# A change to a kernel

A Trainium2 kernel in Tile for eight cores. Each change is traced through the code before it is run; then its result is given, and at the end why.

## The inputs

From the reference program:

~~~python
D_MODEL = 1024
BATCH = 1
SEQ = 1024
DEPTH = 1
PLE_DIM = 256
D_MIX = D_MODEL
GDN_HEADS = 4
GDN_DK = 128
GDN_DV = 128
GDN_QK_W = GDN_HEADS * GDN_DK
GDN_V_W = GDN_HEADS * GDN_DV
GDN_CONV = 4
GDN_CHUNK = 64
CONF_CH = D_MIX - GDN_V_W
CONF_WIDTH = 31
N_GROUPS = 8
EXPERTS_PER_GROUP = 8
N_EXPERTS = N_GROUPS * EXPERTS_PER_GROUP
TOP_K = 2
D_EXPERT = 256
MOE_BLOCK = 128
EPS = 1e-6
IN_COLS = 2 * GDN_QK_W + 2 * GDN_V_W + 2 * GDN_HEADS + 2 * CONF_CH
kernel_name = 'hybrid_gdn_conformer_hmoe_block'
_drawn_inputs = setup_float32
def setup_float32(seed: int = 0) -> dict:
    key = jax.random.key(0)
    ks = jax.random.split(key, 24)
    f32 = jnp.float32
    def nrm(k, shape, scale):
        return jax.random.normal(k, shape, f32) * scale
    def gain(k, shape):
        return 1.0 + 0.05 * jax.random.normal(k, shape, f32)
    dt = jnp.exp(jax.random.uniform(ks[5], (DEPTH, GDN_HEADS), f32, np.log(1e-3), np.log(1e-1)))
    return {
        'x': nrm(ks[0], (BATCH, SEQ, D_MODEL), 1.0),
        'p': nrm(ks[1], (DEPTH, BATCH, SEQ, PLE_DIM), 1.0),
        'g_mix': gain(ks[2], (DEPTH, D_MODEL)),
        'w_in': nrm(ks[3], (DEPTH, D_MODEL, IN_COLS), D_MODEL ** -0.5),
        'w_conv_qkv': nrm(ks[4], (DEPTH, GDN_CONV, 2 * GDN_QK_W + GDN_V_W), GDN_CONV ** -0.5),
        'a_log': jnp.log(jax.random.uniform(ks[6], (DEPTH, GDN_HEADS), f32, 1.0, 16.0)),
        'dt_bias': dt + jnp.log(-jnp.expm1(-dt)),
        'g_gdn_out': gain(ks[7], (DEPTH, GDN_DV)),
        'b_glu': nrm(ks[8], (DEPTH, 2 * CONF_CH), 0.02),
        'w_conv_dw': nrm(ks[9], (DEPTH, CONF_WIDTH, CONF_CH), CONF_WIDTH ** -0.5),
        'b_conv_dw': nrm(ks[10], (DEPTH, CONF_CH), 0.02),
        'ln_conv_g': gain(ks[11], (DEPTH, CONF_CH)),
        'ln_conv_b': nrm(ks[12], (DEPTH, CONF_CH), 0.02),
        'w_out': nrm(ks[13], (DEPTH, D_MIX, D_MODEL), D_MIX ** -0.5),
        'g_moe': gain(ks[14], (DEPTH, D_MODEL)),
        'w_group_router': nrm(ks[15], (DEPTH, D_MODEL, N_GROUPS), D_MODEL ** -0.5),
        'w_expert_router': nrm(ks[16], (DEPTH, D_MODEL, N_EXPERTS), D_MODEL ** -0.5),
        'w_up': nrm(ks[17], (DEPTH, N_EXPERTS, D_MODEL, 2 * D_EXPERT), D_MODEL ** -0.5),
        'w_down': nrm(ks[18], (DEPTH, N_EXPERTS, D_EXPERT, D_MODEL), D_EXPERT ** -0.5),
        'g_ple': gain(ks[19], (DEPTH, D_MODEL)),
        'w_ple_gate': nrm(ks[20], (DEPTH, D_MODEL, D_MODEL), D_MODEL ** -0.5),
        'w_ple_proj': nrm(ks[21], (DEPTH, PLE_DIM, D_MODEL), PLE_DIM ** -0.5),
        'g_final': gain(ks[22], (D_MODEL,)),
    }
def setup_float32(seed=0):
    import zlib
    import numpy as np
    out = dict(_drawn_inputs(seed))
    spreads = {}
    factors = {'b_glu': 3.714, 'ln_conv_b': 4.496, 'g_ple': 6.908}
    for name, (base, spread) in spreads.items():
        noise = np.random.default_rng([zlib.crc32(name.encode()), seed]).standard_normal(out[name].shape)
        drawn = base * np.exp(spread * noise) if base else spread * noise
        out[name] = __import__('jax').numpy.asarray(drawn.astype(out[name].dtype))
    for name, factor in factors.items():
        out[name] = (out[name] * factor).astype(out[name].dtype)
    return out
def setup_inputs():
    return {k: jnp.asarray(v).astype(jnp.bfloat16) for k, v in setup_float32(0).items()}
~~~

## The kernel

This version passes the check below. Parts that the changes do not touch are left out, as marked.

~~~python
import math
import concourse.bass as bass
from concourse import mybir
from concourse.masks import make_identity
from concourse.libnrt import PhysicalAddress, get_dma_mask_from_physical, logical_to_physical_core_id
A = mybir.AluOpType
F = mybir.ActivationFunctionType
X = mybir.AxisListType
f32 = mybir.dt.float32
bf = mybir.dt.bfloat16
u32 = mybir.dt.uint32
ALL = [list(range(8))]
EPS = 1e-6
CAP = 16
def input_shard_spec():
    h4 = ("core_a", "core_b")
    return {
        "w_conv_dw": (None, None, h4),
        "b_conv_dw": (None, h4),
    }
def kernel(tc, ins, outs):
    nc = tc.nc
    out = outs[0]
    V, S, G, T = nc.vector, nc.scalar, nc.gpsimd, nc.tensor
# ... lines 25 to 34 left out
    with P0c as P0, PSc as PS:
        def ps(tag="ps"):
            return PS.tile([128, 512], f32, name=tag, tag=tag, bufs=5 if tag == "ps" else 3)
        def psb(tag="ps"):
            return PS.tile([128, 1024], bf, name=tag + "b", tag=tag, bufs=5 if tag == "ps" else 3)
        def a2a(o, i, pat="R P S F -> S P R F", rep=False):
            with tc.collective(replica_groups=ALL, shared_outs=[o], sems=1) as cc:
                (recv,) = cc.sems
                if rep:
                    inc = cc.remote_dma_broadcast_einops(o, i, remote_sem=recv, repeat=pat)
                else:
                    inc = cc.remote_dma_broadcast_einops(o, i, remote_sem=recv, rearrange=pat)
                cc.wait_inc(recv, inc, acquire=[o])
        t = lambda n, s, d=bf: P0.tile(s, d, name=n)
# ... lines 49 to 72 left out
        q1 = lambda n, s, d=bf: P1.tile(s, d, name=n)
        f2 = lambda n: P1.tile([128, 512], f32, name=n, tag="f2", bufs=4)
        PEc = tc.sbuf_pool(name="pe", bufs=1, side="right")
        PE_ = PEc.__enter__()
        qe = lambda n, s, d=bf: PE_.tile(s, d, name=n)
        wo = q1("wo", [128, 8, 1024])
        xm = PE_.tile([128, 4, 1024], bf, name="xm", tag="xmdw")
# ... lines 80 to 93 left out
        def ldw(b):
            nc.sync.dma_start(out=wi[:, b, :, :], in_=wik[:, :, bass.ds(hd * 128 + cols[b], 128)])
# ... lines 96 to 128 left out
        def ldu(e):
            nc.sync.dma_start(out=wu[:, e], in_=wup[bass.ds(pid * 64 + 8 * e, 8)].rearrange("k p c -> p k c"))
        def sel(o, pat, op, base, cm, fill=0.0):
            G.affine_select(o, o, pattern=pat, compare_op=op, fill=fill, base=base, channel_multiplier=cm)
# ... lines 133 to 157 left out
        jk_ = lambda: P1.tile([128, 1024], bf, name="junk", tag="f2", bufs=4)
        def tr_x(src, P, c0, w):
            pt = psb()
            for k in range(8):
                T.transpose(pt[:, k * 128 : k * 128 + w], src[:, k * 128 : k * 128 + 128], ident[0:P, 0:P])
            V.tensor_tensor(
                n1[:, :, c0 : c0 + w],
                pt[:].rearrange("p (k t) -> p k t", k=8)[:, :, 0:w],
                gA[:, 0:8].unsqueeze(2).broadcast_to([128, 8, w]),
                A.mult,
            )
# ... lines 169 to 178 left out
        R = qe("R", [128, 544], f32)
# ... lines 180 to 219 left out
        kq = q1("kq", [128, 2, 512])
        kT, qT = kq[:, 0, :], kq[:, 1, :]
        vt = q1("vt", [128, 512])
        dq = qe("dq", [128, 12, 128])
        ba = q1("ba", [128, 4, 8], f32)
# ... lines 225 to 228 left out
        gt = P1.tile([128, 2, 4, 128], bf, name="gt", tag="f2", bufs=4)
# ... lines 230 to 233 left out
        LT = q1("LT", [128, 4, 128])
# ... lines 235 to 248 left out
        fz = lambda n: P1.tile([128, 512], f32, name=n, tag="fz", bufs=3)
        wu = t("wu", [128, 8, 8, 512])
        wd = [None]
        def ldu(e):
            nc.sync.dma_start(out=wu[:, e], in_=wup[bass.ds(pid * 64 + 8 * e, 8)].rearrange("k p c -> p k c"))
        def ldd(e):
            nc.sync.dma_start(out=wd[0][:, e], in_=wdn[bass.ds(pid * 16 + 2 * e, 2)].rearrange("k p c -> p k c"))
        def ldue(es, src):
            for e in es:
                G.tensor_copy(wu[0:1, e, 0, 0:1], src)
            for e in es:
                ldu(e)
# ... lines 261 to 265 left out
        AT = q1("AT", [128, 2, 4, 128])
# ... lines 267 to 271 left out
        Yt = q1("Yt", [128, 512])
        zs = q1("zs", [128, 512])
        Sin = q1("Sin", [128, 128])
        o2 = q1("o2", [128, 512])
# ... lines 276 to 283 left out
        with tc.manual_schedule(engines={mybir.EngineType.PE, mybir.EngineType.DVE, mybir.EngineType.Activation}):
            class Fill:
                def __init__(self):
                    self.items, self.pos, self.q, self.done = [], 0, [], set()
                def take(self, n):
                    while self.pos < len(self.items):
                        w, fn = self.items[self.pos]
                        if w and n <= 0:
                            return
                        n -= w
                        self.pos += 1
                        fn()
                def slot(self, n=1):
                    for _ in range(n):
                        if self.q:
                            name, fn = self.q.pop(0)
                            fn()
                            self.done.add(name)
                def need(self, name):
                    while name not in self.done:
                        if self.q:
                            self.slot()
                        else:
                            assert self.pos < len(self.items), name
                            self.take(1)
                def group(self, mms, parts, after=()):
                    def first(fn=mms[0][1]):
                        for x in after:
                            self.need(x)
                        fn()
                    self.items += [(mms[0][0], first)] + mms[1:]
                    self.items.append((0, lambda: self.q.extend(parts)))
            FL = Fill()
            def mm8(b, hf, tile):
                c = slice(272 * hf, 272 * hf + 272)
                def one(k):
                    if k == 0:
                        tile[0] = ps("pf" if b else "ps")
                    T.matmul(tile[0][:, 0:272], lhsT=wi[:, b, k, :], rhs=n1[:, k, c], start=(k == 0), stop=(k == 7))
                return [(1, lambda k=k: one(k)) for k in range(8)]
            def rawev(b, hf, tile):
                c = slice(272 * hf, 272 * hf + 272)
                return lambda: V.tensor_tensor(raw[:, b, c], tile[0][:, 0:272], R[:, c], A.mult)
            pcs = {}
            def conv4m(b, i):
                if i == 0:
                    pcs[b] = ps("pf" if b else "ps")
                db = [1, 0, 2][b]
                T.matmul(pcs[b][:], lhsT=dq[:, 3 * i + db, :], rhs=raw[:, b, 29 + i : 29 + i + 512], start=(i == 0), stop=(i == 3))
            ths = {}
            def conv4t(b):
                ths[b] = f2("th")
                S.activation(ths[b][:], pcs[b][:], F.Tanh, scale=0.5)
            def conv4v(b):
                dst = vt[:] if b == 2 else kq[:, b, :]
                V.scalar_tensor_tensor(dst, ths[b][:], 1.0, pcs[b][:], A.add, A.mult)
            pba = ps("pf")
            pwx = ps()
            def baproj(i):
                for k in range(8):
                    T.matmul(pba[:, 8 * i : 8 * i + 8], lhsT=n1[:, k, 32 + 128 * i : 160 + 128 * i], rhs=wba[:, k, :], start=(k == 0), stop=(k == 7))
            def warm(n, w=512):
                for _ in range(n):
                    T.matmul(pwx[:, 0:w], lhsT=ident[:], rhs=xm[:, 0, 0:w], start=True, stop=True)
            warm(2)
            baproj(0)
            baproj(1)
            pvq = psb()
            T.transpose(pvq[:, 0:20], vA[0:20, :], ident[0:20, 0:20])
            V.tensor_copy(gA[:, 8:20], pvq[:, 8:20])
            for db in (1, 2, 0):
                G.tensor_tensor(
                    dq[:].rearrange("p (i b) c -> p b i c", b=3)[:, db],
                    ident[:].unsqueeze(1).broadcast_to([128, 4, 128]),
                    gA[:, 8:20].rearrange("p (i b) -> p b i", b=3)[:, db].unsqueeze(2).broadcast_to([128, 4, 128]),
                    A.mult,
                )
            tk = [[None], [None]]
            for kind, fn in mm8(0, 0, tk[0]):
                fn()
            baproj(2)
            baproj(3)
            S.activation(al4[:], al4[:], F.Exp)
            S.activation(rs[:], ss[:], F.Ln, bias=epsc[:], scale=1.0 / 1024)
            S.activation(rs[:], rs[:], F.Exp, scale=-0.5)
            for i in range(2):
                S.activation(dR[:, i, :], ident[:], F.Copy, scale=rs[:, i : i + 1])
            V.tensor_tensor(rs[:, 4:5], rs[:, 4:5], jcol[:], A.mult)
            for i in (2, 3):
                V.tensor_scalar(dR[:, i, :], ident[:], rs[:, i : i + 1], None, A.mult)
            V.tensor_scalar(dRh[:], ident[0:32, 0:32], rs[0:32, 4:5], None, A.mult)
            pR, pRh = ps("pf"), ps("pf")
            for i in range(4):
                T.matmul(pR[:, 128 * i : 128 * i + 128], lhsT=onef[:], rhs=dR[:, i, :], start=True, stop=True)
            T.matmul(pRh[:, 0:32], lhsT=onef[0:32, :], rhs=dRh[:], start=True, stop=True)
            V.tensor_copy(sc[:, 20:21], dt4[:, bass.ds(vhd, 1)])
            V.tensor_copy(sc[:, 21:22], al4[:, bass.ds(vhd, 1)])
            V.tensor_tensor(ba[:], pba[:, 0:32].rearrange("p (i c) -> p i c", c=8), rs[:, 0:4].unsqueeze(2).broadcast_to([128, 4, 8]), A.mult)
            V.tensor_scalar(y.unsqueeze(2), ba[:, :, bass.ds(vhd + 4, 1)], sc[:, 20:21], None, A.add)
            V.scalar_tensor_tensor(ay, y, -1.0, y, A.mult, A.max)
            S.activation(ay, ay, F.Exp, scale=-1.0)
            S.activation(ay, ay, F.Ln, bias=1.0)
            S.activation(R[:, 32:544], pR[:], F.Copy)
            S.activation(R[:, 0:32], pRh[:, 0:32], F.Copy)
            S.preload_act_table_set("exp_and_others")
            V.tensor_copy(bet.unsqueeze(2), ba[:, :, bass.ds(vhd, 1)])
            for kind, fn in mm8(0, 1, tk[1]):
                fn()
            V.scalar_tensor_tensor(g, y, 0.0, ay, A.max, A.add)
            V.tensor_scalar(g, g, sc[:, 21:22], -1.0, A.mult, A.mult)
            V.tensor_copy(gb[:, 0], g)
            V.tensor_tensor(gl[:], g, gb[:, 0], A.subtract)
            V.tensor_copy(gb[:, 1], gl[:])
            rawev(0, 0, tk[0])()
            rawev(0, 1, tk[1])()
            S.activation(bet, bet, F.Tanh, scale=0.5)
            for i in range(4):
                V.tensor_scalar(gt[:, 0, i, :], tri[:], g[:, i : i + 1], None, A.mult)
                V.tensor_scalar(gt[:, 1, i, :], tri[:], gl[:, i : i + 1], None, A.mult)
            pg = ps()
            for a in range(2):
                for x_, mk in enumerate((tri[:], sbd[:], hsel[:, 0, :], hsel[:, 1, :])):
                    T.matmul(pg[:, 4 * x_ : 4 * x_ + 4], lhsT=mk, rhs=gb[:, a], start=(a == 0 and x_ == 0), stop=(a == 1 and x_ == 3), skip_group_check=True)
            S.activation(eg, pg[:, 0:16], F.Exp)
            tiles = {n: [None] for n in ("v1", "v0", "g1", "g0", "u1", "u0", "q1", "q0", "z")}
            tg, tu, zt = {}, {}, {}
            def z_one(k):
                if k == 0:
                    tiles["z"][0] = ps("pf")
                T.matmul(tiles["z"][0][:], lhsT=wi[:, 5, k, :], rhs=n1[:, k, 32:544], start=(k == 0), stop=(k == 7))
            def z_a():
                zt["r"] = fz("zr")
                V.tensor_tensor(zt["r"][:], tiles["z"][0][:], R[:, 32:544], A.mult)
            def z_b():
                zt["t"] = fz("tz")
                S.activation(zt["t"][:], zt["r"][:], F.Tanh, scale=0.5)
            def z_c():
                V.scalar_tensor_tensor(zs[:], zt["t"][:], 1.0, zt["r"][:], A.add, A.mult)
            def g_a(hf):
                tg[hf] = fz("tg")
                V.tensor_tensor(tg[hf][:, 0:272], tiles["g%d" % hf][0][:, 0:272], R[:, 272 * hf : 272 * hf + 272], A.mult)
            def g_b(hf):
                S.activation(tg[hf][:, 0:272], tg[hf][:, 0:272], F.Tanh, scale=0.5, bias=bgh)
                G.tensor_scalar(tg[hf][:, 0:272], tg[hf][:, 0:272], 1.0, None, A.add)
            def u_a(hf):
                tu[hf] = fz("tu")
                V.tensor_tensor(tu[hf][:, 0:272], tiles["u%d" % hf][0][:, 0:272], R[:, 272 * hf : 272 * hf + 272], A.mult)
            def u_b(hf):
                c = slice(272 * hf, 272 * hf + 272)
                V.scalar_tensor_tensor(u[:, c], tu[hf][:, 0:272], bu, tg[hf][:, 0:272], A.add, A.mult)
                if hf == 0:
                    V.tensor_scalar(u[:, 0:32], u[:, 0:32], jcol[:], None, A.mult)
            def u_c(hf):
                lo, hi = (272, 544) if hf else (2, 272)
                for b in range(2):
                    V.tensor_copy(u2[0:64, b, lo:hi], u[64 * b : 64 * b + 64, lo:hi])
                    l1 = max(lo, 3)
                    V.tensor_copy(u2[64:128, b, l1 - 1 : hi - 1], u[64 * b : 64 * b + 64, l1:hi])
            pcv = [None]
            def tap(g_):
                if g_ == 0:
                    pcv[0] = ps("pf")
                for b in range(2):
                    T.matmul(pcv[0][64 * b : 64 * b + 64, :], lhsT=dw2[:, b, g_, :], rhs=u2[:, b, 2 + 2 * g_ : 514 + 2 * g_], start=(g_ == 0), stop=(g_ == 15), tile_position=(0, 64 * b))
            FL.group(mm8(2, 1, tiles["v1"]), [("v1", rawev(2, 1, tiles["v1"]))])
            FL.group(mm8(2, 0, tiles["v0"]), [("v0", rawev(2, 0, tiles["v0"]))])
            FL.group(mm8(4, 1, tiles["g1"]), [("g1", lambda: g_a(1))], ["v1"])
            FL.group([(2, lambda i=i: conv4m(2, i)) for i in range(4)], [("c2", lambda: conv4t(2)), ("vt", lambda: conv4v(2))], ["v0"])
            FL.group(mm8(3, 1, tiles["u1"]), [("u1", lambda: u_a(1)), ("gb1", lambda: g_b(1))], ["g1"])
            FL.group(mm8(1, 1, tiles["q1"]), [("q1", rawev(1, 1, tiles["q1"])), ("ub1", lambda: u_b(1))], ["vt"])
            FL.group(mm8(1, 0, tiles["q0"]), [("q0", rawev(1, 0, tiles["q0"])), ("uc1", lambda: u_c(1))], ["u1"])
            FL.group([(2, lambda k=k: z_one(k)) for k in range(3)], [], ["q1"])
            FL.group([(2, lambda i=i: conv4m(1, i)) for i in range(4)], [("c1", lambda: conv4t(1)), ("qT", lambda: conv4v(1))], ["q0"])
            FL.group([(2, lambda k=k: z_one(k)) for k in range(3, 8)], [("z", z_a), ("zb", z_b)], [])
            FL.group(mm8(4, 0, tiles["g0"]), [("g0", lambda: g_a(0)), ("gb0", lambda: g_b(0)), ("zs", z_c)], ["qT"])
            FL.group(mm8(3, 0, tiles["u0"]), [("u0", lambda: u_a(0)), ("ub0", lambda: u_b(0)), ("u2", lambda: u_c(0))], ["z"])
            FL.group([(2, lambda g_=g_: tap(g_)) for g_ in range(16)], [], ["u2"])
            FL.take(3)
            for i in range(4):
                conv4m(0, i)
            FL.take(5)
            conv4t(0)
            V.tensor_scalar(bet, bet, 0.5, 0.5, A.mult, A.add)
            pD = ps()
            for i in range(4):
                T.matmul(pD[:, 128 * i : 128 * i + 128], lhsT=kst[:], rhs=gt[:, 0, i, :], start=True, stop=False)
                T.matmul(pD[:, 128 * i : 128 * i + 128], lhsT=kst[:], rhs=gt[:, 1, i, :], start=False, stop=False)
                T.matmul(pD[:, 128 * i : 128 * i + 128], lhsT=ident[:], rhs=neg[:], start=False, stop=True)
            FL.take(3)
            FL.slot()
            conv4v(0)
            S.activation(Dm[:], pD[:], F.Exp)
            def vkv(i):
                S.activation(vk[:, i, 0:128], ptv[:, 128 * i : 128 * i + 128], F.Copy, scale=sq[:, i : i + 1])
            k2 = P1.tile([128, 512], bf, name="k2", tag="kq2")
            V.tensor_tensor(k2[:], kT, kT, A.mult)
            pG = ps()
            for i in range(4):
                T.matmul(pG[:, 128 * i : 128 * i + 128], lhsT=kT[:, 128 * i : 128 * i + 128], rhs=kT[:, 128 * i : 128 * i + 128], start=True, stop=True)
            ptk = psb("pf")
            for i in range(4):
                T.transpose(ptk[:, 128 * i : 128 * i + 128], kT[:, 128 * i : 128 * i + 128], ident[:])
            k4 = ptk[:, 0:512].rearrange("p (i c) -> p i c", i=4)
            V.tensor_scalar(ngc, eg[:, 0:4], -1.0, None, A.mult)
            for i in range(4):
                S.activation(vk[:, i, 128:256], k4[:, i, :], F.Copy, scale=ngc[:, i : i + 1])
            for i in range(4):
                S.activation(kd[64:128, 1, i, :], k4[64:128, i, :], F.Copy, scale=eg[64:128, 4 + i : 5 + i])
            pk = ps()
            FL.take(1)
            for i in range(4):
                T.matmul(pk[:, i : i + 1], lhsT=k2[:, 128 * i : 128 * i + 128], rhs=ones[:, 0:1], start=True, stop=True)
            V.tensor_scalar(sk, pk[:, 0:4], 4 * EPS, None, A.add)
            V.reciprocal(br2, sk)
            V.tensor_tensor(br2, br2, bet, A.mult)
            G.tensor_tensor(sq, sk, phalf[:, 0:4], A.pow)
            lmb = lambda li, n: lm[:, li, :].unsqueeze(1).broadcast_to([128, n, 128])
            for gp in range(2):
                r = slice(2 * gp, 2 * gp + 2)
                for i in (2 * gp, 2 * gp + 1):
                    V.scalar_tensor_tensor(LT[:, i, :], pG[:, 128 * i : 128 * i + 128], br2[:, i : i + 1], Dm3[:, i, :], A.mult, A.mult)
                V.tensor_tensor(Mb[:, 0, r], LT[:, r], lmb(0, 2), A.mult)
                V.tensor_tensor(Um[:, r], ident[:].unsqueeze(1).broadcast_to([128, 2, 128]), Mb[:, 0, r], A.subtract)
            V.tensor_tensor(Mb[:, 1], LT[:], lmb(1, 4), A.mult)
            FL.need("v0")
            V.tensor_tensor(kd[0:64, 0], k4[0:64], eg[0:64, 4:8].unsqueeze(2).broadcast_to([64, 4, 128]), A.mult)
            for li in range(2, 6):
                G.tensor_tensor(Mb[:, li], LT[:], lm[:, li, :].unsqueeze(1).broadcast_to([128, 4, 128]), A.mult)
            G.tensor_tensor(dg[:], ident[:].unsqueeze(1).broadcast_to([128, 8, 128]), eg[:, 8:16].unsqueeze(2).broadcast_to([128, 8, 128]), A.mult)
            dE = P1.tile([128, 4, 128], bf, name="dE", tag="kq2")
            G.tensor_tensor(dE[:], ident[:].unsqueeze(1).broadcast_to([128, 4, 128]), eg[:, 0:4].unsqueeze(2).broadcast_to([128, 4, 128]), A.mult)
            dwu = PE_.tile([128, 4096], bf, name="dwu", tag="xmdw")
            dw2 = dwu[:, 0:2048].rearrange("p (b g c) -> p b g c", b=2, g=16)
            u2 = dwu[:, 2048:3136].rearrange("p (b t) -> p b t", b=2)
            def Um0T(gp):
                r = slice(2 * gp, 2 * gp + 2)
                pt0 = psb()
                for i in (2 * gp, 2 * gp + 1):
                    T.transpose(pt0[:, 128 * (i % 2) : 128 * (i % 2) + 128], Um[:, i, :], ident[:])
                S.activation(Tm[:, r].rearrange("p i c -> p (i c)"), pt0[:, 0:256], F.Copy)
            pTs = {}
            def lvP(li, gp):
                r = slice(2 * gp, 2 * gp + 2)
                pP = ps()
                for ii in range(2):
                    i = 2 * gp + ii
                    T.matmul(pP[:, 128 * ii : 128 * ii + 128], lhsT=Mb[:, li, i, :], rhs=Tm[:, i, :], start=True, stop=True)
                S.activation(nP[:, r, :].rearrange("p i c -> p (i c)"), pP[:, 0:256], F.Copy, scale=-1.0)
                if li < 5:
                    pTs[gp] = ps()
                    for ii in range(2):
                        T.matmul(pTs[gp][:, 128 * ii : 128 * ii + 128], lhsT=ident[:], rhs=Tm[:, 2 * gp + ii, :], start=(ii == 0), stop=False, skip_group_check=True)
            def lvT(li, gp):
                r = slice(2 * gp, 2 * gp + 2)
                if li < 5:
                    for ii in range(2):
                        i = 2 * gp + ii
                        T.matmul(pTs[gp][:, 128 * ii : 128 * ii + 128], lhsT=Um[:, i, :], rhs=nP[:, i, :], start=False, stop=(ii == 1), skip_group_check=True)
                pX = ps()
                for ii in range(2):
                    i = 2 * gp + ii
                    T.matmul(pX[:, 128 * ii : 128 * ii + 128], lhsT=nP[:, i, :], rhs=Um[:, i, :], start=True, stop=True)
                if li < 5:
                    S.activation(Tm[:, r, :].rearrange("p i c -> p (i c)"), pTs[gp][:, 0:256], F.Copy)
                V.tensor_tensor(Um[:, r, :], pX[:, 0:256].rearrange("p (i c) -> p i c", i=2), Um[:, r, :], A.add)
            FL.take(7)
            Um0T(0)
            FL.take(1)
            Um0T(1)
            for li in range(1, 6):
                lvP(li, 0)
                lvP(li, 1)
                FL.take(1)
                if li == 5:
                    for i in range(4):
                        vkv(i)
                lvT(li, 0)
                lvT(li, 1)
                FL.slot([0, 1, 1, 2, 2, 2][li])
                if li < 5:
                    FL.take(2)
                if li == 1:
                    FL.need("v0")
                    pvb = psb("pf")
                    T.transpose(pvb[:, 0:28], vB[0:28, :], ident[0:28, 0:28])
                    T.transpose(pvb[:, 64:96], vC[:], ident[0:32, 0:32])
                    V.tensor_copy(vT[:], pvb[:, 0:24])
                    V.tensor_copy(vB2[:], pvb[:, 24:28])
                    V.tensor_copy(vCT[:], pvb[:, 64:96])
                    V.tensor_scalar(vT[:, 16:24], vT[:, 16:24], 0.5, None, A.mult)
                    V.tensor_scalar(vB2[:, 3:4], vB2[:, 3:4], 0.5, None, A.mult)
                    for hf in range(2):
                        G.tensor_tensor(
                            dwu[:, 1024 * hf : 1024 * hf + 1024].rearrange("p (a c) -> p a c", a=16),
                            sel4[:].unsqueeze(1).broadcast_to([128, 16, 64]),
                            vCT[:, 16 * hf : 16 * hf + 16].unsqueeze(2).broadcast_to([128, 16, 64]),
                            A.mult,
                        )
                    G.memset(u2[64:128, :, 543:544], 0.0)
                if li == 4:
                    FL.need("vt")
                    ptv = psb("pf")
                    for i in range(4):
                        T.transpose(ptv[:, 128 * i : 128 * i + 128], vt[:, 128 * i : 128 * i + 128], ident[:])
            def mk_uw(gp):
                for i in (2 * gp, 2 * gp + 1):
                    pU = ps()
                    T.matmul(pU[:, 0:256], lhsT=Um[:, i, :], rhs=vk[:, i, :], start=True, stop=True)
                    if i % 2:
                        S.activation(uw[:, i, :], pU[:, 0:256], F.Copy, scale=br2[:, i : i + 1])
                    else:
                        V.tensor_scalar(uw[:, i, :], pU[:, 0:256], br2[:, i : i + 1], None, A.mult)
            def mk_AT(gp):
                for h in (1, 0):
                    pA = ps()
                    T.matmul(pA[:, 0:256], lhsT=ident[:], rhs=dg[:, 4 * h + 2 * gp : 4 * h + 2 * gp + 2, :], start=True, stop=False, skip_group_check=True)
                    for m in range(2):
                        i = 2 * gp + m
                        T.matmul(pA[:, 128 * m : 128 * m + 128], lhsT=uw[:, i, 128:256], rhs=kd[:, h, i, :], start=False, stop=(m == 1), skip_group_check=True)
                    dst = AT[:, h, 2 * gp : 2 * gp + 2, :].rearrange("p i c -> p (i c)")
                    if h:
                        V.tensor_copy(dst, pA[:, 0:256])
                    else:
                        S.activation(dst, pA[:, 0:256], F.Copy)
            pks = {}
            def kdm(n):
                i, h = n // 2, n % 2
                pks[n] = ps()
                T.matmul(pks[n][:, 0:128], lhsT=kd[:, h, i, :], rhs=uw[:, i, 0:128], start=True, stop=(n == 0))
            def xfm(n):
                i, h = n // 2, n % 2
                pX1 = ps()
                T.matmul(pX1[:, 0:128], lhsT=AT[:, h, i, :], rhs=Xf[:, n, :], start=True, stop=True)
                S.activation(Xf[:, n + 1, :], pX1[:, 0:128], F.Copy)
            mk_uw(0)
            FL.take(1)
            mk_uw(1)
            FL.take(3)
            kdm(0)
            S.activation(Xp[:, 1, :], pks[0][:, 0:128], F.Copy)
            mk_AT(0)
            kdm(1)
            mk_AT(1)
            q2 = P1.tile([128, 512], bf, name="q2", tag="kq2")
            for n in range(1, 8):
                i, h = n // 2, n % 2
                T.matmul(pks[n][:, 0:128], lhsT=AT[:, h, i, :], rhs=Xp[:, n, :], start=False, stop=True)
                S.activation(Xp[:, n + 1, :], pks[n][:, 0:128], F.Copy)
                if n < 7:
                    kdm(n + 1)
                xfm(n - 1)
                FL.slot([0, 2, 1, 2, 2, 2, 1, 1][n])
                if n == 2:
                    pE = ps("pf")
                    T.matmul(pE[:], lhsT=ones[:], rhs=dE[:].rearrange("p i c -> p (i c)"), start=True, stop=True)
                    egb = f2("egb")
                    V.tensor_copy(egb[:], pE[:])
                else:
                    FL.take(3)
            inc0 = cc.remote_dma_broadcast_einops(Sall[:], Xp[:, 8, :], remote_sem=cc.sems[0], repeat="R P F -> S P R F")
            cc.wait_inc(cc.sems[0], inc0, acquire=[Sall[:]])
            ldue([2, 3, 4], Xp[0:1, 8, 0:1])
            FL.need("qT")
            G.tensor_tensor(Qd[:], qT, egb[:], A.mult)
            G.tensor_tensor(q2[:], qT, qT, A.mult)
            FL.need("z")
            pGq = ps()
            for i in range(4):
                T.matmul(pGq[:, 128 * i : 128 * i + 128], lhsT=kT[:, 128 * i : 128 * i + 128], rhs=qT[:, 128 * i : 128 * i + 128], start=True, stop=True)
            V.tensor_tensor(qkT[:].rearrange("p i c -> p (i c)"), pGq[:], Dm[:], A.mult)
            FL.need("zs")
            S.preload_act_table_set("natural_log_exp_and_others")
            pQ = ps()
            for i in range(4):
                T.matmul(pQ[:, 128 * i : 128 * i + 128], lhsT=uw[:, i, 128:256], rhs=qkT[:, i, :], start=True, stop=True)
            V.tensor_tensor(Qe[:], Qd[:], pQ[:], A.add)
            po_ = ps()
            for i in range(4):
                T.matmul(po_[:, 128 * i : 128 * i + 128], lhsT=uw[:, i, 0:128], rhs=qkT[:, i, :], start=(i == 0), stop=False, skip_group_check=True)
            FL.take(8)
            pY = ps()
            for n in range(8):
                T.matmul(pY[:, 64 * n : 64 * n + 64], lhsT=Xf[:, n, :], rhs=Qe[:, 64 * n : 64 * n + 64], start=True, stop=True)
            S.activation(Yt[:], pY[:], F.Copy)
            for n in range(8):
                T.matmul(po_[:, 64 * n : 64 * n + 64], lhsT=Xp[:, n, :], rhs=Qe[:, 64 * n : 64 * n + 64], start=False, stop=False, skip_group_check=True)
            pM = ps()
            T.matmul(pM[:], lhsT=e128[:], rhs=q2[:], start=True, stop=False)
            FL.slot(2)
            V.tensor_scalar(Sin[:], Sall[:, bass.ds(vsl, 1), :].rearrange("p a b -> p (a b)"), jcol[:], None, A.mult)
            T.matmul(po_[:], lhsT=Sin[:], rhs=Yt[:], start=False, stop=True, skip_group_check=True)
            S.activation(o2[:], po_[:], F.Square)
            FL.need("u2")
            V.scalar_tensor_tensor(oz[:], po_[:], ggo, zs[:], A.mult, A.mult)
            FL.take(6)
            T.matmul(pM[:], lhsT=o128[:], rhs=o2[:], start=False, stop=True)
            FL.take(99)
            fr = f2("fr")
            S.activation(fr[:], pM[:], F.Ln, bias=eps2c[:])
            S.activation(frb[:], fr[:], F.Exp, scale=-0.5)
            S.preload_act_table_set("exp_and_others")
            yg = q1("yg", [128, 8, 64])
            V.tensor_tensor(yg[:].rearrange("p a b -> p (a b)"), oz[:], frb[:], A.mult)
            inc1 = cc.remote_dma_broadcast_einops(mixg[:], yg[:], remote_sem=cc.sems[2], rearrange="R P S F -> S P R F")
            V.tensor_scalar(cT[:].rearrange("p a b -> p (a b)"), pcv[0][:], 0.5, bcv, A.mult, A.add)
            inc2 = cc.remote_dma_broadcast_einops(mixc[:], cT[:], remote_sem=cc.sems[1], rearrange="R P S F -> S P R F")
            phs = [ps("pf"), ps("pf")]
            for n in range(2):
                T.matmul(phs[n][:], lhsT=ident[:], rhs=xo[:, 512 * n : 512 * n + 512], start=True, stop=False)
            cc.wait_inc(cc.sems[2], inc1, acquire=[mixg[:]])
            for n in range(2):
                for h in range(4):
                    T.matmul(phs[n][:], lhsT=mixg[:, 2 * h : 2 * h + 2, :], rhs=wo[:, h, 512 * n : 512 * n + 512], start=False, stop=False)
            cc.wait_inc(cc.sems[1], inc2, acquire=[mixc[:]])
            pww = ps()
            c2 = q1("c2", [128, 512])
            mc = mixc[:].rearrange("p a b -> p (a b)")
            V.tensor_tensor(c2[:], mc, mc, A.mult)
            pS = ps("pf")
            for a, src in ((0, mc), (1, c2[:])):
                for h in range(4):
                    T.matmul(pS[:, 128 + a : 129 + a], lhsT=src[:, 128 * h : 128 * h + 128], rhs=oc[:, 0:1], start=(h == 0), stop=(h == 3))
                if a == 0:
                    for h in range(4):
                        T.matmul(pS[:, 0:128], lhsT=oc[:], rhs=mc[:, 128 * h : 128 * h + 128], start=(h == 0), stop=(h == 3))
            lt_ = P1.tile([128, 512], f32, name="lt", tag="fz", bufs=3)
            mu, v1, dl = lt_[:, 0:128], lt_[:, 130:131], lt_[:, 256:384]
            V.tensor_scalar(v1, pS[:, 128:129], pS[:, 128:129], None, A.mult)
            V.tensor_tensor(v1, pS[:, 129:130], v1, A.subtract)
            V.tensor_scalar(v1, v1, 0.0, EPS, A.max, A.add)
            G.tensor_tensor(v1, v1, mhalf[:, 0:1], A.pow)
            V.tensor_copy(mu, pS[:, 0:128])
            cnb_ = P1.tile([128, 512], f32, name="cnb", tag="fz", bufs=3)
            cnb = cnb_[:].rearrange("p (i c) -> p i c", i=4)
            cn_ = P1.tile([128, 512], f32, name="cn", tag="fz", bufs=3)
            cn = cn_[:].rearrange("p (i c) -> p i c", i=4)
            V.tensor_tensor(cn, mc.rearrange("p (h c) -> p h c", h=4), mu.unsqueeze(1).broadcast_to([128, 4, 128]), A.subtract)
            S.activation(dl, ident[:], F.Copy, scale=v1)
            for _ in range(5):
                T.matmul(pww[:], lhsT=ident[:], rhs=wo[:, 0, 0:512], start=True, stop=True)
            pS2 = ps("pf")
            T.matmul(pS2[:, 0:128], lhsT=onef[:], rhs=dl, start=True, stop=True)
            tl_ = P1.tile([128, 512], f32, name="tl", tag="f2", bufs=4)
            tl = tl_[:].rearrange("p (i c) -> p i c", i=4)
            yc = q1("yc", [128, 4, 128])
            def ln_a(h):
                V.scalar_tensor_tensor(cn[:, h, :], cn[:, h, :], vT[:, 16 + h : 17 + h], pS2[:, 0:128], A.mult, A.mult)
                S.activation(tl[:, h, :], cn[:, h, :], F.Tanh, bias=vT[:, 20 + h : 21 + h])
            def ln_b(h):
                (G if h < 2 else V).tensor_scalar(cnb[:, h, :], cn[:, h, :], vT[:, 20 + h : 21 + h], None, A.add)
            def ln_c(h):
                V.scalar_tensor_tensor(yc[:, h, :], tl[:, h, :], 1.0, cnb[:, h, :], A.add, A.mult)
                for n in range(2):
                    T.matmul(phs[n][:], lhsT=yc[:, h, :], rhs=wo[:, 4 + h, 512 * n : 512 * n + 512], start=False, stop=(h == 3))
            for _ in range(5):
                T.matmul(pww[:], lhsT=ident[:], rhs=wo[:, 0, 0:512], start=True, stop=True)
            for fn, h in ((ln_a, 0), (ln_b, 0), (ln_a, 1), (ln_b, 1), (ln_a, 2), (ln_a, 3), (ln_b, 2), (ln_c, 0), (ln_b, 3), (ln_c, 1), (ln_c, 2), (ln_c, 3)):
                fn(h)
        exc.__exit__(None, None, None)
        PEc.__exit__(None, None, None)
        PWc = tc.sbuf_pool(name="pw", bufs=1, side="right", reuse_waits="tile")
        PW = PWc.__enter__()
        wd[0] = PW.tile([128, 8, 2, 1024], bf, name="wd")
        G.tensor_copy(wd[0][0:1, 0:4, 0, 0:1], cT[0:1, 0:4, 0:1])
        G.tensor_copy(wu[0:1, 5:7, 0, 0:1], cT[0:1, 0:2, 0:1])
        for l, e in ((ldd, 0), (ldd, 1), (ldd, 2), (ldd, 3), (ldu, 5), (ldu, 6)):
            l(e)
        P1c.__exit__(None, None, None)
        with tc.sbuf_pool(name="p2", bufs=1, reuse_waits="tile") as P2:
            q2_ = lambda n, s, d=bf: P2.tile(s, d, name=n)
            st = q2_("st", [128, 24], f32)
            jk = q2_("jk", [128, 512])
            hb = P2.tile([128, 1024], bf, name="hb", tag="hb")
            hT = P2.tile([128, 8, 128], bf, name="hT", tag="hT")
            def tr_h(src, dst, gv):
                for hf in range(2):
                    pt = psb()
                    for kk in range(4):
                        k = 4 * hf + kk
                        T.transpose(pt[:, 128 * kk : 128 * kk + 128], src[:, 128 * k : 128 * k + 128], ident[:])
                    if hf:
                        V.tensor_tensor(dst[:, 4:8, :], pt[:, 0:512].rearrange("p (k t) -> p k t", k=4), gv[:, 4:8].unsqueeze(2).broadcast_to([128, 4, 128]), A.mult)
                    else:
                        for k in range(4):
                            S.activation(dst[:, k, :], pt[:, 128 * k : 128 * k + 128], F.Copy, scale=gv[:, k : k + 1])
            rst_ = st[:, 2:3]
            xr = P2.tile([128, 1024], bf, name="xr", tag="xrof")
            lg = q2_("lg", [128, 72], f32)
            m8 = q2_("m8", [128, 16], f32)
            i8 = q2_("i8", [128, 16], u32)
            eq2 = q2_("eq2", [128, 2, 8])
            goh = q2_("goh", [128, 8])
            pr = q2_("pr", [128, 8, 8], f32)
            ing = q2_("ing", [128, 8], f32)
            M12 = q2_("M12", [128, 2, 64])
            Mm = q2_("Mm", [128, 64])
            ps_ = q2_("ps_", [128, 64])
            O = q2_("O", [128, 4, 8, 2, 16])
            def build_O(q, E=V):
                src = ps_[:].rearrange("p (c i) -> p c i", c=8)[:, :, 2 * q : 2 * q + 2]
                for ii in range(2):
                    r = E.tensor_tensor(O[:, q, :, ii, :], src[:, :, ii].unsqueeze(2).broadcast_to([128, 8, 16]), iob[:].unsqueeze(1).broadcast_to([128, 8, 16]), A.is_equal)
                return r
            mreg = tc.manual_schedule(engines={mybir.EngineType.PE})
            mreg.__enter__()
            S.activation(hb[:, 0:512], phs[0][:], F.Copy)
            V.tensor_copy(hb[:, 512:1024], phs[1][:])
            hg = P2.tile([128, 1024], f32, name="hg", tag="hg")
            for n in range(2):
                G.tensor_tensor(hg[:, 512 * n : 512 * n + 512], hb[:, 512 * n : 512 * n + 512], gmr[:, 512 * n : 512 * n + 512], A.mult)
            with tc.high_priority():
                tr_h(hb, hT, gmoe)
            S.activation(jk[:], hb[:, 0:512], F.Square, accum_out=st[:, 0:1])
            V.scalar_tensor_tensor(xr[:, 0:512], hb[:, 512:1024], 1.0, hb[:, 512:1024], A.mult, A.mult, accum_out=st[:, 1:2])
            V.tensor_tensor(rst_, st[:, 0:1], st[:, 1:2], A.add)
            V.tensor_scalar(rst_, rst_, 1.0 / 1024, EPS, A.mult, A.add)
            G.tensor_tensor(rst_, rst_, mhalf[:, 0:1], A.pow)
            for n in range(2):
                S.activation(hs[:, 512 * n : 512 * n + 512], phs[n][:], F.Copy)
            pl = ps()
            for k in range(8):
# ... lines 805 to 844 left out
            Xr = [None] + [q2_("Xr%d" % q, [128, 8, 8, 32]) for q in (1, 2, 3)]
            xin = lambda e, k: Xe[e][:, :, k, :] if e < 2 else Xr[e // 2][:, :, k, (e % 2) * 16 : (e % 2) * 16 + 16]
            acts = {}
            def up(e):
                pu = ps()
                for m in (0, 1, 2, 3):
                    for k in range(8):
                        T.matmul(pu[:, 128 * m : 128 * m + 128], lhsT=wu[:, e, k, 128 * m : 128 * m + 128], rhs=xin(e, k), start=(k == 0), stop=(k == 7))
                ta = P2.tile([128, 256], f32, name="ta", tag="ta", bufs=2)
                S.activation(ta[:], pu[:, 0:256], F.Tanh, scale=0.5)
                V.scalar_tensor_tensor(ta[:], ta[:], 1.0, pu[:, 0:256], A.add, A.mult)
                act = P2.tile([128, 2, 128], bf, name="act", tag="act", bufs=2)
                r = V.tensor_tensor(act[:].rearrange("p a b -> p (a b)"), ta[:], pu[:, 256:512], A.mult)
                acts[e] = act
                return r
            with tc.collective(replica_groups=ALL, shared_outs=[r[:] for r in Xe + Xr[1:]], sems=5) as cc:
                incs = []
                def xsend(o, i):
                    incs.append(cc.remote_dma_broadcast_einops(o.rearrange("p r k f -> p r (k f)"), i.rearrange("p r k f -> p r (k f)"), remote_sem=cc.sems[len(incs)], rearrange="R P S F -> S P R F"))
                Xs = P2.tile([128, 2, 8, 8, 16], bf, name="Xs0", tag="xs", bufs=4)
# ... lines 865 to 878 left out
                for q in range(1, 4):
# ... lines 880 to 882 left out
                    Xs = P2.tile([128, 8, 8, 32], bf, name="Xs%d" % q, tag="xs", bufs=4)
# ... lines 884 to 908 left out
            Yrs = [P2.tile([128, 2, 1024], bf, name="Yr%d" % a, tag="yr", bufs=4) for a in range(4)]
            def down(e):
                pc, ee = divmod(e, 2)
                if ee == 0:
                    Yps[pc] = P2.tile([128, 2, 1024], bf, name="Yp", tag="xs", bufs=4)
# ... lines 914 to 926 left out
            def rwait(k):
                ccr.wait_inc(ccr.sems[k], rinc[k], acquire=[Yrs[k][:]] if k < 3 else [Yrs[3][:, k - 3, :]])
            def comb(pc, ns=(0, 1)):
                for n in ns:
                    for ee in range(2):
                        e = 2 * pc + ee
                        T.matmul(pc2[n][:], lhsT=Gm[:, e, :], rhs=Yrs[pc][:, ee, 512 * n : 512 * n + 512], start=(e == 0), stop=(e == 7))
            def overflow():
                nmax = nc.values_load(cmi[0:1, 0:1], min_val=0, max_val=256)
                with tc.If(nmax > CAP):
                    wuF = [P2.tile([128, 4, 512], bf, name="wuF%d" % a, tag="xs", bufs=4) for a in range(2)]
                    wdF = P2.tile([128, 2, 1024], bf, name="wdF", tag="xs", bufs=4)
                    wx = P2.tile([128, 2048], bf, name="wx", tag="xs", bufs=4)
                    xT = wx[:, 0:1024].rearrange("p (k t) -> p k t", k=8)
                    aF = wx[:, 1024:1280].rearrange("p (k t) -> p k t", k=2)
                    tF = P2.tile([128, 256], f32, name="tF", tag="ta", bufs=2)
                    fo = P2.tile([128, 256], f32, name="fo", tag="ta", bufs=2)
# ... lines 944 to 986 left out
            def gates():
# ... lines 988 to 1006 left out
                OG = P2.tile([128, 8, 8, 16], bf, name="OG", tag="hb2")
# ... lines 1008 to 1051 left out
            hb2 = P2.tile([128, 1024], bf, name="hb2", tag="hb2")
            hT2 = P2.tile([128, 8, 128], bf, name="hT2", tag="hT")
            with tc.high_priority():
# ... lines 1055 to 1061 left out
                tq = P2.tile([128, 1024], bf, name="tq", tag="hb")
# ... lines 1063 to 1088 left out
            of = P2.tile([128, 1024], bf, name="of", tag="xrof")
            oa = [P2.tile([128, 8, 256], bf, name="oa%d" % n, tag="xs", bufs=4) for n in range(4)]
# ... lines 1091 to 1118 left out
~~~

## The check

Each version is built for the chip and then run in the instruction-level simulator with its race detector on. The run must end, and the outputs must be finite and agree with the reference within bounds. A version can fail by a data race, a semaphore race, a deadlock, NaN or inf, wrong values, a read of memory that it has not written, or a refusal by the build. The simulator fills memory that was never written with NaN and refuses most reads of bytes that still belong to an earlier tile. Tile gives a tile its slot at its first write; tiles of one tag take their slots in the order in which the code first writes them, while other ready work may be reordered; a deadlock over slots is found when the kernel is built.

## Change 1, to the kernel above

~~~diff
--- before.py
+++ after.py
@@ -449,14 +449,14 @@
             FL.group(mm8(2, 0, tiles["v0"]), [("v0", rawev(2, 0, tiles["v0"]))])
             FL.group(mm8(4, 1, tiles["g1"]), [("g1", lambda: g_a(1))], ["v1"])
             FL.group([(2, lambda i=i: conv4m(2, i)) for i in range(4)], [("c2", lambda: conv4t(2)), ("vt", lambda: conv4v(2))], ["v0"])
-            FL.group(mm8(3, 1, tiles["u1"]), [("u1", lambda: u_a(1)), ("gb1", lambda: g_b(1))], ["g1"])
-            FL.group(mm8(1, 1, tiles["q1"]), [("q1", rawev(1, 1, tiles["q1"])), ("ub1", lambda: u_b(1))], ["vt"])
-            FL.group(mm8(1, 0, tiles["q0"]), [("q0", rawev(1, 0, tiles["q0"])), ("uc1", lambda: u_c(1))], ["u1"])
+            FL.group(mm8(1, 1, tiles["q1"]), [("q1", rawev(1, 1, tiles["q1"]))], ["g1"])
+            FL.group(mm8(1, 0, tiles["q0"]), [("q0", rawev(1, 0, tiles["q0"])), ("gb1", lambda: g_b(1))], ["vt"])
             FL.group([(2, lambda k=k: z_one(k)) for k in range(3)], [], ["q1"])
             FL.group([(2, lambda i=i: conv4m(1, i)) for i in range(4)], [("c1", lambda: conv4t(1)), ("qT", lambda: conv4v(1))], ["q0"])
             FL.group([(2, lambda k=k: z_one(k)) for k in range(3, 8)], [("z", z_a), ("zb", z_b)], [])
-            FL.group(mm8(4, 0, tiles["g0"]), [("g0", lambda: g_a(0)), ("gb0", lambda: g_b(0)), ("zs", z_c)], ["qT"])
-            FL.group(mm8(3, 0, tiles["u0"]), [("u0", lambda: u_a(0)), ("ub0", lambda: u_b(0)), ("u2", lambda: u_c(0))], ["z"])
+            FL.group(mm8(3, 1, tiles["u1"]), [("zs", z_c), ("u1", lambda: u_a(1)), ("ub1", lambda: u_b(1)), ("uc1", lambda: u_c(1))], ["qT"])
+            FL.group(mm8(4, 0, tiles["g0"]), [("g0", lambda: g_a(0)), ("gb0", lambda: g_b(0))], ["z"])
+            FL.group(mm8(3, 0, tiles["u0"]), [("u0", lambda: u_a(0)), ("ub0", lambda: u_b(0)), ("u2", lambda: u_c(0))], ["u1"])
             FL.group([(2, lambda g_=g_: tap(g_)) for g_ in range(16)], [], ["u2"])
             FL.take(3)
             for i in range(4):
@@ -651,7 +651,7 @@
             for i in range(4):
                 T.matmul(pGq[:, 128 * i : 128 * i + 128], lhsT=kT[:, 128 * i : 128 * i + 128], rhs=qT[:, 128 * i : 128 * i + 128], start=True, stop=True)
             V.tensor_tensor(qkT[:].rearrange("p i c -> p (i c)"), pGq[:], Dm[:], A.mult)
-            FL.need("zs")
+            FL.need("gb0")
             S.preload_act_table_set("natural_log_exp_and_others")
             pQ = ps()
             for i in range(4):
~~~

### Trace

1. Hunk 1 reorders the `FL.group` list. After `c2` it now runs q1, q0, three z matmuls, c1, five z matmuls, u1, g0, u0, taps. It moves `gb1` behind `q0`, and `ub1`, `uc1` and `zs` into the u1 group. It touches PSUM tag `pf` (3 banks), tag `fz` (3 slots), `raw`, `u`, `u2`, `zs` and queue order on PE, DVE and ACT. Hunk 2 changes `FL.need("zs")` to `FL.need("gb0")`, just before the table preload. No shape, index or semaphore call changes.

2. Early trips. `take(3)` and `take(5)` issue v1's eight matmuls; `take(3)` issues v0 k0-2; `FL.slot()` evicts v1. `ptk` takes a second `pf` bank beside v0. `FL.take(1)` adds v0 k3; `FL.need("v0")` issues k4-7 and evicts v0; the `kd[0:64, 0]` write is then ptk's last reader. `take(7)` and `take(1)` finish g1. All this is unchanged.

3. Can a `pf` first write wait on a reader emitted later?
- li=1: c2 opens (g1, c2 held), then `slot(1)` runs `g_a(1)`; `pvb` opens with c2 held and is drained at once.
- li=2: c2 finishes.
- li=3: q1 k0 opens (c2, q1); `slot(2)` runs c2 and vt; k1-2 follow.
- li=4: k3-5; `FL.need("vt")` is already met; `ptv` opens (q1, ptv).
- li=5: k6; `vkv` drains ptv.

Never more than two banks are held at an opening, the new one included.

4. Next, `take(1)` finishes q1 and `take(3)` opens q0 (q1, q0 held).
- n=1: `slot(2)` evicts q1; q0 k3-5.
- n=2: `pE` opens beside q0 and is copied to `egb`.
- n=3: q0 k6-7, then z k0 (`need("q1")` met; q0, z held).
- n=4: `slot(2)` runs q0 and gb1; z k1-2.
- n=5: c1 opens (`need("q0")` met; z, c1 held).
- n=6: c1 ends.
- n=7: slot runs `conv4t(1)`; z k3-4.

`FL.need("qT")` runs `conv4v(1)`; `FL.need("z")` issues k5-7 and runs `z_a`. No bank is then held, which closes the bank question to this point.

5. `FL.need("gb0")` first pops zb. It then issues u1 k0-7, whose `need("qT")` is met, and pops zs, u1, ub1, uc1 in that order. It issues g0 (`need("z")` met) and pops g0 and gb0. `FL.take(8)` issues all of u0, whose `need("u1")` is met. `slot(2)` and `FL.need("u2")` finish the u0 parts before `take(6)` reaches the taps. No name is awaited that is missing from the list.

6. Does `fz` run out, given that tg1 now lives far longer? First writes go tg1, zr, tz, tu1, tg0, tu0. With tg1, zr and tz all three slots are full. tu1 is the fourth and needs a release: `("zs", z_c)` stands ahead of `u1`, and `z_c` is the last reader of both zr and tz, emitted earlier on the same DVE order. tu1 takes one, `ub1` frees tg1 and tu1, and tg0 and tu0 follow with room. The order "zs" before "u1" closes it.

7. Is a bias or buffer read before its write? `g_b(1)` reads `bgh`, and it now runs at n=4, after the li=1 vector setup; its definition is left out, but the move is later than before. `u_b(1)` reads tg1 after the GpSimd add in `g_b(1)`, a tracked dependency. GpSimd waits there only for the ACT Tanh, so no cycle forms. `c1` reads `raw[:, 1]` after both halves, guarded by FIFO queue order and `["q0"]`.

8. Does `u2` stay complete? `u_c(1)` writes lower columns 272-543 and upper 271-542; `u_c(0)` writes lower 2-271 and upper 2-270; the memset gives upper column 543. Taps read from 2 through 543. Each half is copied after its own `u_b`, and `u_c(1)` never reads columns below 272. Coverage is exact.

9. Is the activation table wrong for any Tanh? The Trainium skill (ScalarE: Activation LUTs) says a function missing from the active set yields garbage silently. The Tanh calls in zb, gb1 and gb0 are all emitted before the `natural_log_exp_and_others` preload, because of `FL.need("gb0")`. Remaining u0 parts use only DVE. `zs` is also done, ahead of `oz`.

10. `f2`: egb opens at n=2, th for c1 at n=7; with four slots and earlier th tiles consumed, it fits.

11. Nothing survives. The riskiest access is tu1's first write with tg1 still held; `z_c` queued before `u_a(1)` closes it. Left-out tile definitions (`u`, `raw`) keep slight doubt. The forecast is a pass.

Verdict before the run: it passes the check (chance of passing: 92 in 100).

### Result

The version passed the check.

## Why change 1 passed

A near version deadlocked:

~~~text
concourse.bass_interp.DeadlockException: Deadlock detected!
Tile tu_907 (needed by I-908, InstTensorTensor from kernel.py::430) is waiting for a slot of tag 'fz' of pool 'p1' (bufs=3); all of that tag's slots are held by tg_622, tz_896, zr_888.
If the tiles on a line above must be live at the same time, raise bufs= for their tag or give some of them another tag.
Core 0, ins I-909, InstTensorScalarPtr from kernel.py::433 deadlocked waiting for instruction I-908, InstTensorTensor from kernel.py::430 to complete in instruction I-909
[cut]
~~~

From that version to this one:

~~~diff
--- before.py
+++ after.py
@@ -455,6 +455,6 @@
             FL.group([(2, lambda i=i: conv4m(1, i)) for i in range(4)], [("c1", lambda: conv4t(1)), ("qT", lambda: conv4v(1))], ["q0"])
             FL.group([(2, lambda k=k: z_one(k)) for k in range(3, 8)], [("z", z_a), ("zb", z_b)], [])
-            FL.group(mm8(3, 1, tiles["u1"]), [("u1", lambda: u_a(1)), ("ub1", lambda: u_b(1)), ("uc1", lambda: u_c(1))], ["qT"])
-            FL.group(mm8(4, 0, tiles["g0"]), [("g0", lambda: g_a(0)), ("gb0", lambda: g_b(0)), ("zs", z_c)], ["z"])
+            FL.group(mm8(3, 1, tiles["u1"]), [("zs", z_c), ("u1", lambda: u_a(1)), ("ub1", lambda: u_b(1)), ("uc1", lambda: u_c(1))], ["qT"])
+            FL.group(mm8(4, 0, tiles["g0"]), [("g0", lambda: g_a(0)), ("gb0", lambda: g_b(0))], ["z"])
             FL.group(mm8(3, 0, tiles["u0"]), [("u0", lambda: u_a(0)), ("ub0", lambda: u_b(0)), ("u2", lambda: u_c(0))], ["u1"])
             FL.group([(2, lambda g_=g_: tap(g_)) for g_ in range(16)], [], ["u2"])
@@ -652,5 +652,5 @@
                 T.matmul(pGq[:, 128 * i : 128 * i + 128], lhsT=kT[:, 128 * i : 128 * i + 128], rhs=qT[:, 128 * i : 128 * i + 128], start=True, stop=True)
             V.tensor_tensor(qkT[:].rearrange("p i c -> p (i c)"), pGq[:], Dm[:], A.mult)
-            FL.need("zs")
+            FL.need("gb0")
             S.preload_act_table_set("natural_log_exp_and_others")
             pQ = ps()
~~~

The place that could break is tag `fz` with `bufs=3`. `gb1` now runs at n = 4, but its `tg` stays live until `u_b(1)`. `z_a` then takes `zr` and `z_b` takes `tz`, so all three slots are full until `z_c` runs, and the first write of `tu` in `u_a(1)`, the fourth tile, needs one of them freed. The list `[("zs", z_c), ("u1", lambda: u_a(1)), ...` keeps it right: `z_c` is the last reader of `zr` and `tz` and comes ahead of `u_a(1)`.

The near version had `z_c` after `g0` and `gb0`, in the next group. DVE order is fixed there by `tc.manual_schedule`, so `u_a(1)` (I-908) waited for a slot. Two holders, `tz_896` and `zr_888`, could be freed only by `z_c`, queued behind it. The third, `tg_622`, could be freed only by `u_b(1)`, also behind it: the blocked I-909, at `kernel.py::433`. The message names exactly these three holders. The deciding rule is the message's: a tile waits while all slots of its tag are held; the fixed queue order comes from the code.

With `z_c` gone from the g0 group, `FL.need("gb0")` emits everything through `gb0`, so its Tanh still precedes the table preload.

On a chip. No chip run of this version is shown, and a pass in the simulator leaves that open.

The trace in hindsight. The forecast was right. Step 6 decided it: tg1, zr and tz fill three slots, tu1 is the fourth, and `z_c` precedes it. The recount of steps 2 to 5 agrees, including two `pf` banks at most at an opening. Step 8's columns agree as well: 2 to 543, with column 543 of the upper half from the memset.

Step 7's "FIFO queue order" for `raw[:, 1]` holds for the list `FL.q`: `self.q.pop(0)` runs q1's part before q0's, so `["q0"]` puts both writes ahead of `c1` in emission order. The step leaves unsaid that DVE writes and PE reads, so Tile's tracked dependency supplies the wait.

Step 7 also rested on the left-out definition of `bgh`. Step 11's doubt about left-out `u` and `raw` is settled for the simulator only.

To carry over. When parts of a fixed-order schedule are regrouped, list the first writes of each small tag in the new order and check that the last readers freeing a slot are queued ahead of the write that needs it.
